# A change to a kernel

A Trainium2 kernel in Tile. Each change is traced through the code before it is run; then its result is given, and at the end why.

## The inputs

From the reference program:

~~~python
D_MODEL = 1024
BATCH = 1
SEQ = 2048
DEPTH = 1
D_INNER = 2 * D_MODEL
CONV_WIDTH = 4
EPS = 1e-6
LRU_WIDTH = D_INNER // 4
LRU_HEADS = 8
LRU_HEAD_DIM = LRU_WIDTH // LRU_HEADS
LRU_C = 8.0
HG_WIDTH = D_INNER // 4
HG_HEAD_DIM = 128
HG_HEADS = HG_WIDTH // HG_HEAD_DIM
HG_CHUNK = 64
SSD_WIDTH = D_INNER // 2
SSD_HEAD_DIM = 64
SSD_HEADS = SSD_WIDTH // SSD_HEAD_DIM
SSD_GROUPS = 2
SSD_STATE = 128
SSD_CHUNK = 128
SSD_CONV_DIM = SSD_WIDTH + 2 * SSD_GROUPS * SSD_STATE
SPLIT_SIZES = (LRU_WIDTH, LRU_WIDTH,
               HG_WIDTH, HG_WIDTH, HG_WIDTH, HG_WIDTH,
               SSD_WIDTH, SSD_CONV_DIM, SSD_HEADS)
N_IN = sum(SPLIT_SIZES)
kernel_name = "hybrid_rglru_hgrn2_ssd_parallel_heads"
_first_inputs = setup_inputs
_narrow_inputs = setup_inputs
~~~

The reference program's inputs, by name, type and shape:

~~~text
x: float32 [1, 2048, 1024]
c: float32 [1, 1024]
norm_w: float32 [1, 1024]
w_ada: float32 [1, 1024, 3072]
b_ada: float32 [1, 3072]
w_in: float32 [1, 1024, 5648]
lru_conv_w: float32 [1, 4, 512]
lru_conv_b: float32 [1, 512]
lru_wa: float32 [1, 8, 64, 64]
lru_ba: float32 [1, 8, 64]
lru_wx: float32 [1, 8, 64, 64]
lru_bx: float32 [1, 8, 64]
lru_lambda: float32 [1, 512]
hg_lb_logits: float32 [1, 512]
hg_norm_w: float32 [1, 512]
ssd_conv_w: float32 [1, 4, 1536]
ssd_conv_b: float32 [1, 1536]
ssd_dt_bias: float32 [1, 16]
ssd_a_log: float32 [1, 16]
ssd_d: float32 [1, 16]
ssd_norm_w: float32 [1, 1024]
w_out: float32 [1, 2048, 1024]
final_norm_w: float32 [1024]
~~~

## The kernel

This version passes the check below. Parts that the changes do not touch are left out, as marked.

~~~python
import itertools
from contextlib import ExitStack
import concourse.bass as bass
import concourse.tile as tile
from concourse import mybir
from concourse._compat import with_exitstack
F32 = mybir.dt.float32
F32R = mybir.dt.float32r
BF16 = mybir.dt.bfloat16
U8 = mybir.dt.uint8
AF = mybir.ActivationFunctionType
ALU = mybir.AluOpType
MUL, ADD, SUB, MAX, MIN = ALU.mult, ALU.add, ALU.subtract, ALU.max, ALU.min
PSUM = bass.MemoryType.PSUM
DRAM = bass.MemoryType.DRAM
P = 128
D = 1024
KT = D // P
T = 2048
TB = 512
NTB = T // TB
EPS = 1e-6
C_LX, C_LG, C_HQ, C_HF, C_HI, C_HG, C_SZ, C_SX, C_DT = (
    0, 512, 1024, 1536, 2048, 2560, 3072, 4096, 5632)
_COLS = {}
# ... lines 26 to 28 left out
                  ("hlb", 4), ("hnw", 4), ("scw", 48), ("scb", 12),
                  ("snw", 8), ("sd", 8)):
    _COLS[_name] = (_n, _w)
    _n += _w
NCOL = _n
NTMP = 32
NW = 8
PROG = ("X0 D0 w0 D1 D2 S0 U8 A0 Q0 U1 C0 D3 R0 W0 A1 U1 C1 H00 D4 A2 M00 C2 H01 w1 W1 D5 A3 M01 C3 H02 D6 A4 M02 C4 H03 X1 "
        "A5 M03 C5 H04 D7 A6 M04 C6 H05 S1 M05 H06 Q1 A7 R1 M06 C7 H10 H07 B K M10 H11 M11 H12 M07 H13 M12 H14 M13 "
        "H15 M14 H16 M15 H17 E M16 M17")
LW = 4
BW = (4, 1)
L0 = 0.01
@with_exitstack
def trunk(ctx, tc, x, x_t, w_mod, w_gate, w_in, w_out, wa, wx, cols, rows, ident_in,
          tri_in, masks_in, onehot_in, out):
    nc = tc.nc
    V, S, G, PE = nc.vector, nc.scalar, nc.gpsimd, nc.tensor
    cpool = ctx.enter_context(tc.tile_pool(name="cpool", bufs=1))
    dpool = ctx.enter_context(tc.tile_pool(name="dpool", bufs=1, space=DRAM))
    ps_mm = ctx.enter_context(tc.tile_pool(name="ps_mm", bufs=3, space=PSUM))
    ps_sc = ctx.enter_context(tc.tile_pool(name="ps_sc", bufs=2, space=PSUM))
    ps_oy = ctx.enter_context(tc.tile_pool(name="ps_oy", bufs=1, space=PSUM))
    ps_ms = ctx.enter_context(tc.tile_pool(name="ps_ms", bufs=2, space=PSUM))
    def bank(pool, tag, name, shape=(P, TB)):
        return pool.tile(list(shape), F32, tag=tag, name=name)
    def act(o, i, f, **kw):
        S.activation(o, i, f, **kw)
    def tt(e, o, a, b, op):
        e.tensor_tensor(o, a, b, op=op)
    def stt(o, a, s, b, op0, op1):
        V.scalar_tensor_tensor(o, a, s, b, op0=op0, op1=op1)
    ident = cpool.tile([P, P], F32, name="ident")
    nc.sync.dma_start(ident, ident_in)
    col = cpool.tile([P, NCOL], F32, name="col")
    nc.sync.dma_start(col, cols)
    def cc(name, i=0, n=1):
        s = _COLS[name][0]
        return col[:, s + i:s + i + n]
    ones = cpool.tile([P, P], F32, name="ones")
    V.memset(ones, 1.0)
    tri = cpool.tile([P, P], F32, name="tri")
    maskd = cpool.tile([P, 32], F32, name="maskd")
    masks = cpool.tile([P, 5, 32], U8, name="masks")
    rowp = cpool.tile([P, 32], F32, name="rowp")
    ohf = cpool.tile([P, 2, 8], F32, name="ohf")
    wab = cpool.tile([P, 2, 4, P], F32, name="wab")
    gsc = cpool.tile([P, 2, 8], F32, name="gsc")
    omlb = cpool.tile([P, 2, 4], F32, name="omlb")
    cpos = cpool.tile([P, 2, 4], F32, name="cpos")
    aneg = cpool.tile([P, 16], F32, name="aneg")
    cond = cpool.tile([P, 8], F32, name="cond")
    condz = cpool.tile([P, 8, 32], F32, name="condz")
    dhalf = cpool.tile([P, 8], F32, name="dhalf")
    halo = cpool.tile([P, 16, 3], F32, name="halo")
    lcar = cpool.tile([P, 4], F32, name="lcar")
    epsc = cpool.tile([P, 3], F32, name="epsc")
    ssq = cpool.tile([P, 3, 16], F32, name="ssq")
    rstd = cpool.tile([P, 3, 16], F32, name="rstd")
    yscr = [dpool.tile([4, P, 16, P], F32, name=f"yscr{i}") for i in range(NTB)]
    hp = ctx.enter_context(tc.tile_pool(name="hp", bufs=16))
    wp = ctx.enter_context(tc.tile_pool(name="wp", bufs=NW))
    tp = ctx.enter_context(tc.tile_pool(name="tp", bufs=2))
    ph1 = ExitStack()
    hpool = ph1.enter_context(tc.tile_pool(name="hpool", bufs=1))
    def tmp(name, shape=(P, TB), dt=F32, bufs=None):
        n = 1
        for d_ in shape[1:]:
            n *= d_
        if n * (2 if dt == BF16 else 4) >= 2048 and bufs is None:
            return tp.tile(list(shape), dt, tag="t", name=name, bufs=NTMP)
        kw = {} if bufs is None else {"bufs": bufs}
        return tp.tile(list(shape), dt, tag=name, name=name, **kw)
    def softplus(o, i, n, a_=None):
        e = tmp("sp_e", (P, n), bufs=1)
        w = tmp("sp_w", (P, n), bufs=1)
        z = tmp("sp_z", (P, n), bufs=1)
        p = tmp("sp_p", (P, n), bufs=1)
        stt(e, i, -1.0, i, MUL, MIN)
        (a_ or act)(e, e, AF.Exp)
        V.tensor_scalar(w, e, 2.0, None, op0=ADD)
        V.reciprocal(w, w)
# ... lines 111 to 113 left out
        V.tensor_scalar(p, w, ks[10], ks[9], op0=MUL, op1=ADD)
        for k in range(8, -1, -1):
            tt(V, p, p, w, MUL)
            V.tensor_scalar(p, p, ks[k], None, op0=ADD)
        stt(p, p, 2.0, z, MUL, MUL)
        stt(o, i, 0.0, p, MAX, ADD)
    def split(hi, lo, raw, eng=G, dep=None):
        after(S.activation(hi, raw, AF.Copy), None if eng is V else dep)
        after(eng.tensor_tensor(lo, raw, hi, op=SUB), dep if eng is V else None)
    NOSYNC = mybir.DependencyInfo(mybir.DependencyClass.NoSync, mybir.DependencyReason.DATA)
    def after(ins, name):
        if name is not None:
            tc.add_manual_dep(ins.ins, name, NOSYNC, reason="slot")
    last = [None]
    def sact(o, i, f, **kw):
        d_ = S.activation(o, i, f, **kw)
        after(d_, last[0])
        last[0] = d_.ins.name
    class Blocks:
        def __init__(self):
            self.todo, self.free, self.dep = [], NW, None
        def pump(self):
            while self.todo and self.todo[0].slots <= self.free:
                b = self.todo.pop(0)
                self.free -= b.slots
                b.load(self.dep)
        def retire(self, b, name):
            self.free += b.slots
            self.dep = name
            self.pump()
    blocks = Blocks()
    wts = {}
    class OBlock:
        slots = 2
        def __init__(self, k, pool=None, tag=None, dep=None):
            self.k, self.pool, self.tag = k, pool, tag
            if pool is wp:
                blocks.todo.append(self)
            else:
                self.load(dep)
        def load(self, dep):
            k, w = self.k, []
            for hl in range(2):
                if self.pool is not None:
                    t_ = self.pool.tile([P, D], F32R, tag=self.tag, name="wo")
                    w.append([t_[:, 0:TB], t_[:, TB:D]])
                else:
                    w.append([tmp("wo", (P, TB), F32R) for _ in range(2)])
            for nn in range(2):
                hi, lo = w[0][nn], w[1][nn]
                raw = tmp("rawo")
                d_ = nc.sync.dma_start(raw, w_out[k * P:(k + 1) * P, nn * TB:(nn + 1) * TB])
                after(d_, dep)
                if k >= 8:
                    act(hi, raw, AF.Copy, scale=cc("snw", k - 8))
# ... lines 169 to 172 left out
    class WBlock:
        slots = 2
        def __init__(self, c0, uses):
            self.c0, self.uses, self.raw = c0, uses, {}
            blocks.todo.append(self)
        def alloc(self):
            self.hl = [wp.tile([P, KT, P], F32R, tag="w", name="w") for _ in range(2)]
        def fetch(self, kh, dep=None):
            raw = self.raw[kh] = tmp("raw", (P, KT // 2, P))
            d_ = nc.sync.dma_start(raw, w_in[kh * 512:(kh + 1) * 512, self.c0:self.c0 + P]
                                   .rearrange("(k p) c -> p k c", p=P))
            after(d_, dep)
        def parts(self, kh, dep=None, e=G):
            ks = slice(4 * kh, 4 * kh + 4)
            split(self.hl[0][:, ks], self.hl[1][:, ks], self.raw[kh], e, dep)
        def load(self, dep):
            self.alloc()
            for kh in range(2):
                self.fetch(kh, dep)
                self.parts(kh)
        def used(self, name):
            self.uses -= 1
            if self.uses == 0:
                blocks.retire(self, name)
    class TBlock(WBlock):
        def alloc(self):
            self.hl = [Halves([None, None]), Halves([None, None])]
        def parts(self, kh, dep=None, e=G):
            hi, lo = [tmp("wt", (P, KT // 2, P), F32R) for _ in range(2)]
            self.hl[0].ts[kh], self.hl[1].ts[kh] = hi, lo
            split(hi, lo, self.raw[kh], e, dep)
        def used(self, name):
            pass
    class Halves:
        def __init__(self, ts):
            self.ts = ts
        def __getitem__(self, ix):
            return self.ts[ix[1] // 4][:, ix[1] % 4, :]
    class VBlock(WBlock):
        slots = 4
        def load(self, dep):
# ... lines 214 to 218 left out
            for kh in range(2):
                hi, lo = [wp.tile([P, KT // 2, 264], F32R, tag="w", name="vw") for _ in range(2)]
# ... lines 221 to 229 left out
    def load_x(tb, ts=None):
        r = []
        for k in range(KT):
            t_ = ts[k // 2][:, k % 2] if ts else tmp("xt")
            nc.sync.dma_start(t_, x_t[k * P:(k + 1) * P, tb * TB:(tb + 1) * TB])
            r.append(t_)
        return r
    def rsqrt_cols(st):
        sact(st, st, AF.Sqrt, scale=1.0 / D, bias=epsc[:, 0:1])
        V.reciprocal(st, st)
        return st
    def norm_stats(tb):
        st = tmp("xst", (P, 2, 4), bufs=2)
        for n in range(2):
            for i in range(4):
                r0 = tb * TB + i * P
                xr = tmp("xr")
                nc.sync.dma_start(xr, x[r0:r0 + P, n * TB:(n + 1) * TB])
                act(xr, xr, AF.Square, accum_out=st[:, n, i:i + 1])
        tt(V, st[:, 0], st[:, 0], st[:, 1], ADD)
        return st[:, 0]
    def norm_sum(xs, sqs):
        a = sqs[0][:, 0]
        for k in range(KT):
            sq = sqs[k // 2][:, k % 2]
            act(sq, xs[k], AF.Square)
            if k > 0:
                d_ = V.tensor_tensor(a, a, sq, op=ADD)
        return a, d_.ins.name
    def norm_cols(a):
        ps = bank(ps_ms, "ms", "ps_ss")
        for i in range(4):
            PE.matmul(ps[:, i:i + 1], a[:, i * P:(i + 1) * P], ones[:, 0:1], start=True, stop=True)
        st = tmp("xsc", (P, 4), bufs=2)
        sact(st, ps[:, 0:4], AF.Sqrt, scale=1.0 / D, bias=epsc[:, 0:1])
        V.reciprocal(st, st)
        return st
    def norm_rows(st):
        ps = bank(ps_ms, "ms", "ps_rb")
        for i in range(4):
            PE.matmul(ps[:, i * P:(i + 1) * P], st[:, i:i + 1].to_broadcast([P, P]), ident, start=True, stop=True)
        rb = tmp("rb")
        act(rb, ps, AF.Copy)
        return rb
    def h_pre(xs, rb, k):
        stt(xs[k], xs[k], gsc[:, 1, k:k + 1], rb, MUL, MUL)
    def h_tile(xs, k, dep=None):
        ht = hp.tile([P, 2, TB], F32R, tag="h", name="ht")
        d_ = S.activation(ht[:, 0], xs[k], AF.Identity, bias=gsc[:, 0, k:k + 1])
        after(d_, dep)
        stt(ht[:, 1], xs[k], gsc[:, 0, k:k + 1], ht[:, 0], ADD, SUB)
        return ht, d_.ins.name
    PASSES = ((0, 0), (0, 1), (1, 0))
    def proj_mm(ps, b, ht, k):
        for n, (wl, hl) in enumerate(PASSES):
            d_ = PE.matmul(ps, b.hl[wl][:, k, :], ht[:, hl, :], start=(k == 0 and n == 0),
                           stop=(k == KT - 1 and n == 2))
        return d_.ins.name
    def v_mm(ps, b, ht, k, c):
        for n, (hl, wl) in enumerate(PASSES):
            d_ = PE.matmul(ps[:, 0:264], ht[:, hl, c * P:(c + 1) * P], b.vw[k // 4][wl][:, k % 4, :],
                           start=(k == 0 and n == 0), stop=(k == KT - 1 and n == 2))
        return d_.ins.name
    h_use = {}
    def p_proj(b, hts, name, done):
        st = {}
        def piece(k):
            if k == 0:
                st["ps"] = bank(ps_mm, "mm", name)
            u = proj_mm(st["ps"], b, hts[k], k)
            h_use[id(hts[k])] = u
            if k == KT - 1:
                done(st["ps"])
                b.used(u)
        return [lambda k=k: piece(k) for k in range(KT)]
    def p_v(b, hts, v, dtr, p):
        st = {}
        def piece(c, k0):
            if k0 == 0:
                st["ps"] = bank(ps_mm, "mm", "ps_v")
            for k in (k0, k0 + 1):
                u = v_mm(st["ps"], b, hts[k], k, c)
            if k0 == KT - 2:
                v_out(st["ps"], v, dtr, p, c)
                b.used(u)
        return [lambda c=c, k=k: piece(c, k) for c in range(4) for k in range(0, KT, 2)]
    def v_out(ps, v, dtr, p, c):
        act(v[0][:, c], ps[:, 0:P], AF.Copy)
        act(v[1][:, c], ps[:, P:2 * P], AF.Copy)
        act(dtr[:, c, 8 * p:8 * p + 8], ps[:, 256:264], AF.Copy)
    def weave(pieces, branches):
        n = sum(c for _, c in branches)
# ... lines 322 to 335 left out
    VBL, WBL = [], []
# ... lines 337 to 340 left out
    for half in range(2):
        for p in range(2):
            if half == 0 and p == 0:
                WBL += [WBlock(C_HF, 2), WBlock(C_HQ, 2), TBlock(C_HG, 2)]
                blocks.todo.clear()
                blocks.free -= 4
            VBL.append(VBlock(p, 8))
            for h in (2 * p, 2 * p + 1):
                for c0 in (C_HF, C_HQ, C_HG):
                    if half == 1 or h > 0:
                        WBL.append(WBlock(c0 + h * P, 2))
        for g in range(2):
            for n in range(2):
                WBL.append(WBlock(C_SX + 1024 + 256 * n + g * P, 2))
            for j in range(4):
                WBL.append(WBlock(C_SX + (4 * g + j) * P, 2))
                WBL.append(WBlock(C_SZ + (4 * g + j) * P, 2))
        for i in range(4):
            WBL.append(WBlock(C_LX + i * P, 2))
            WBL.append(WBlock(C_LG + i * P, 2))
    for k in (4, 5, 10, 11):
        OBlock(k, wp, "w")
    mas, mws = {}, {}
    def mod_dma(j):
        mws[j] = []
        for q in range(4):
            wt = tmp("wta", (P, 2, 2 * P))
            nc.sync.dma_start(wt, w_mod[j, :, q * TB:(q + 1) * TB].rearrange("p (k c) -> p k c", k=2))
            mws[j].append(wt)
    def mod_mm(j):
        psm = bank(ps_ms, "ms", "psm")
        for k in range(KT):
            r = k % 4
            PE.matmul(psm[32 * r:32 * r + 32, 0:2 * P], condz[:, k, :], mws[j][k // 2][:, k % 2],
                      start=k < 4, stop=k >= 4)
        mas[j] = tmp("macc")
        act(mas[j][:, 0:2 * P], psm[:, 0:2 * P], AF.Copy)
    def mod_col(j):
        ma = mas.pop(j)
        psm = bank(ps_ms, "ms", "psm")
        for i in range(2):
            PE.matmul(psm[:, i:i + 1], ma[:, i * P:(i + 1) * P], ones[:, 0:1], start=True, stop=True)
        stt(gsc[:, 1, j:j + 1], psm[:, 1:2], 1.0, cc("b_scale", j), ADD, ADD)
        tt(V, gsc[:, 1, j:j + 1], gsc[:, 1, j:j + 1], cc("norm_w", j), MUL)
        tt(V, gsc[:, 0, j:j + 1], psm[:, 0:1], cc("b_shift", j), ADD)
    G.memset(wab, 0.0)
    G.memset(halo, 0.0)
    G.memset(lcar, 0.0)
    tc_pe = tc.manual_schedule(engines={mybir.EngineType.PE})
    tc_pe.__enter__()
    sel = hpool.tile([P, 2, 8], F32R, name="sel")
    def consts(dep):
        mf = tmp("mf", (P, 6, 32), bufs=1)
        for d_, s_ in ((mf, masks_in), (ohf, onehot_in), (tri, tri_in)):
            after(nc.sync.dma_start(d_, s_), dep)
        for gi, wsrc in ((0, wa), (1, wx)):
            for hh in range(2):
                after(nc.sync.dma_start(wab[hh * 64:(hh + 1) * 64, gi, :, hh * 64:(hh + 1) * 64],
                                        wsrc.rearrange("(t two) i j -> two i t j", two=2)[hh]), dep)
        after(nc.sync.dma_start(rowp, rows[0:1, 0:32].to_broadcast([P, 32])), dep)
        V.tensor_copy(maskd, mf[:, 0])
        V.tensor_copy(masks, mf[:, 1:6])
        V.tensor_copy(sel, ohf)
    def early():
        e4 = tmp("e4", (P, 4), bufs=1)
        p4 = tmp("p4", (P, 4), bufs=1)
        cs4 = tmp("cs4", (P, 4), bufs=1)
        tt(V, e4, cc("hlb", 0, 4), cc("hlb", 0, 4), MAX)
        tt(V, e4, cc("hlb", 0, 4), e4, SUB)
        sact(e4, e4, AF.Exp)
        V.reciprocal(p4, e4)
        tt(V, p4, e4, p4, MUL)
        V.tensor_copy(cs4, p4)
        tt(V, omlb[:, 0], cs4, p4, SUB)
        V.tensor_scalar(omlb[:, 1], omlb[:, 0], -1.0, 1.0, op0=MUL, op1=ADD)
        V.tensor_scalar(e4, cc("lam", 0, 4), -1.0, None, op0=MUL)
        softplus(cpos[:, 1], e4, 4, sact)
        V.tensor_scalar(cpos[:, 1], cpos[:, 1], 8.0, None, op0=MUL)
        V.tensor_scalar(cpos[:, 0], cpos[:, 1], -1.0, None, op0=MUL)
        V.tensor_scalar(dhalf, cc("sd", 0, 8), 0.5, None, op0=MUL)
# ... lines 421 to 424 left out
    for h in range(4):
        st = hpool.tile([P, P], F32, name=f"hst{h}")
        hst.append(st)
    for j in range(8):
        sst.append(hpool.tile([P, P], F32, name=f"sst{j}"))
    ssb = hpool.tile([P, 8, P], F32, name="ssb")
    G.memset(ssb, 0.0)
    def conv(ps, wi, wname, bname, i):
        raw = tmp("craw", (P, TB + 3))
        act(raw[:, 0:3], halo[:, wi, :], AF.Copy)
        act(raw[:, 3:], ps, AF.Copy)
        a = tmp("cacc")
        act(a, ps, AF.Identity, scale=cc(wname, 4 * i + 3), bias=cc(bname, i))
        act(halo[:, wi, :], ps[:, TB - 3:TB], AF.Copy)
        for k in range(3):
            stt(a, raw[:, k:k + TB], cc(wname, 4 * i + k), a, MUL, ADD)
        return a, raw[:, 0:TB]
    def put_y(tb, kt, y):
        nc.scalar.dma_start(yscr[tb][:, :, kt, :].rearrange("t p n -> p t n"),
                          y.rearrange("p (t n) -> p t n", n=P))
    def stats(acc, fam, tb):
        yield
        pq = bank(ps_ms, "ms", "pq")
        for i in range(4):
            PE.matmul(pq[:, i:i + 1], acc[:, i * P:(i + 1) * P], ones[:, 0:1], start=True, stop=True)
        act(ssq[:, fam, 4 * tb:4 * tb + 4], pq[:, 0:4], AF.Copy)
        yield
    evac = [None]
    def hg_f(ps_f, h):
        f = tmp("hg_f")
        K = tmp("hg_k")
        after(S.activation(f, ps_f, AF.Sigmoid), evac[0])
        act(K, ps_f, AF.Sigmoid, scale=-1.0)
        V.tensor_scalar(f, f, omlb[:, 1, h:h + 1], omlb[:, 0, h:h + 1], op0=MUL, op1=ADD)
        return f, K
    def hg_q(ps_q, f, h):
        QQ = tmp("hg_q", (P, 2, TB), bufs=4)
        q = QQ[:, 0]
        after(S.activation(q, ps_q, AF.Sigmoid), evac[0])
        stt(q, q, omlb[:, 1, h:h + 1], ps_q, MUL, MUL)
        tt(G, QQ[:, 1], q, f, MUL)
        return QQ
    def hg_g(ps_g, h):
        gs = tmp("hg_g")
        after(S.activation(gs, ps_g, AF.Sigmoid), evac[0])
        stt(gs, gs, cc("hnw", h), ps_g, MUL, MUL)
        return gs
    def hgrn(h, tbs, fq, vs, acc, first):
# ... lines 473 to 477 left out
        def blocks32(out, mv, rs=range(4), w=32, sh=0):
            for n in range(2):
                for c in range(4):
                    for r in rs:
                        o = c * P + 32 * r
                        PE.matmul(out(n, c, r), Ks[n][:, o:o + 32], mv[n][..., o + sh:o + sh + 32],
                                  start=True, stop=True)
        def at(bk, slot):
            return lambda n, c, r: bk[32 * r:32 * r + 32, slot, 4 * n + c]
        def pick(li, src):
            V.copy_predicated(sq, masks[:, li, :].unsqueeze(1).to_broadcast(B8), src)
        for li in range(7):
# ... lines 490 to 501 left out
            elif li == 3:
                b2 = bank(ps_sc, "sc", "ps_sB", (P, 2, 8, 32))
                blocks32(at(b2, 0), Qs)
                pick(1, b1[:, 0])
# ... lines 506 to 508 left out
            elif li == 5:
                b3 = bank(ps_sc, "sc", "ps_sB", (P, 2, 8, 32))
                blocks32(at(b3, 0), Qs, (0, 2), 32, 32)
                pick(3, b2[:, 0])
# ... lines 513 to 516 left out
                for r in (0, 2):
                    act(ssb[32 * r:32 * r + 32, :, 32 * r + 32:32 * r + 64], b3[32 * r:32 * r + 32, 0], AF.Copy)
            else:
                pC = bank(ps_ms, "ms", "ps_sC", (P, 8, 64))
                for n in range(2):
                    for c in range(4):
                        o = c * P
                        PE.matmul(pC[0:64, 4 * n + c], Ks[n][:, o:o + 64], Qs[n][:, o + 64:o + P],
                                  start=True, stop=True)
                act(ssb[0:64, :, 64:P], pC[0:64], AF.Copy)
            yield LW
            for n in range(2):
                Qv = Qs[n].rearrange("p (b two m) -> p b two m", two=2, m=m)
                Kv = Ks[n].rearrange("p (b two m) -> p b two m", two=2, m=m)
                Tv = Tm[n].rearrange("p (b two) -> p b two", two=2)
                tt(V, Qv[:, :, 1, :], Qv[:, :, 1, :], Tv[:, :, 0:1].to_broadcast([P, nb, m]), MUL)
                tt(V if li < 2 else G, Kv[:, :, 0, :], Kv[:, :, 0, :],
                   Tv[:, :, 1:2].to_broadcast([P, nb, m]), MUL)
                Tn = tmp(f"hg_t{li}", (P, nb), bufs=2)
                tt(V, Tn, Tv[:, :, 0], Tv[:, :, 1], MUL)
                Tm[n] = Tn
        kts = []
        for n in range(2):
            pk = bank(ps_ms, "ms", "ps_kt", (P, 4, P))
            for c in range(4):
                PE.transpose(pk[:, c], Ks[n][:, c * P:(c + 1) * P], ident)
            kt = tmp("hg_kt", (P, 4, P))
            act(kt, pk, AF.Copy)
            kts.append(kt)
        yield 2
        pkvs = []
        for n, tb in enumerate(tbs):
            pkv = bank(ps_ms, "ms", "ps_kv", (P, 4, P))
            for c in range(4):
                PE.matmul(pkv[:, c], kts[n][:, c], vs[tb][:, c], start=True, stop=True)
            pkvs.append(pkv)
        yield 2
        st = hst[h]
        for n, tb in enumerate(tbs):
            v, gs, f, pkv = vs[tb], GS[n], Fs[n], pkvs[n]
            po = bank(ps_oy, "oy", "ps_o", (P, 4, P))
            for c in range(4):
                ci = 4 * tb + c
                PE.matmul(po[:, c], v[:, c], ssb[:, 4 * n + c], start=True, stop=ci == 0)
                if ci == 0:
                    V.tensor_copy(st, pkv[:, c])
                else:
                    PE.matmul(po[:, c], st, Qs[n][:, c * P:(c + 1) * P], start=False, stop=True)
                    if ci < 4 * NTB - 1:
                        stt(st, st, Tm[n][:, c:c + 1], pkv[:, c], MUL, ADD)
                if c < 3:
                    yield
            pof = po.rearrange("p c n -> p (c n)")
            if not first:
                act(f, pof, AF.Square)
                tt(G, acc[tb], acc[tb], f, ADD)
            else:
                act(acc[tb], pof, AF.Square)
            tt(V, gs, pof, gs, MUL)
            put_y(tb, 4 + h, gs)
            yield
    HGW = 7 * LW + 12
    crs = {}
    def ssd_bc(g, tb, B2, C2, da, r):
        pt = bank(ps_ms, "ms", "ps_bt", (P, 4, P))
        for c in range(4):
            PE.transpose(pt[:, c], B2[:, c * P:(c + 1) * P], ident)
        bt = tmp("s_btok", (P, 4, P))
        act(bt, pt, AF.Copy)
        yield
        pg = bank(ps_ms, "ms", "ps_g", (P, 4, P))
        for c in range(4):
            PE.matmul(pg[:, c], B2[:, c * P:(c + 1) * P], C2[:, c * P:(c + 1) * P], start=True, stop=True)
        gm = tmp("s_gm", (P, 4, P))
        tt(V, gm, pg, tri.unsqueeze(1).to_broadcast([P, 4, P]), MUL)
        yield
        if g == 0:
            crs[tb] = ssd_cr(da)
        r[tb] = (bt, gm, C2, crs[tb])
        yield
    def ssd_dt(tb, dtr, r):
        xr = tmp("d_x", (P, 4, 16), bufs=1)
        tt(V, xr, dtr, rowp[:, 0:16].unsqueeze(1).to_broadcast([P, 4, 16]), ADD)
        dt = xr
        softplus(dt.rearrange("p c h -> p (c h)"), xr.rearrange("p c h -> p (c h)"), 64)
        da = tmp("d_a", (P, 4, 16))
        tt(V, da, dt, aneg.unsqueeze(1).to_broadcast([P, 4, 16]), MUL)
        dc = da
        pc = bank(ps_ms, "ms", "ps_cum", (P, 2, 64))
        PE.matmul(pc[:, 0], tri, dc.rearrange("p c h -> p (c h)"), start=True, stop=True)
        PE.matmul(pc[:, 1], ones, dc.rearrange("p c h -> p (c h)"), start=True, stop=True)
        d = tmp("d_all", (P, 4, 64))
        cum, dtp, ew, et = (d[:, i] for i in range(4))
        V.tensor_copy(cum, pc[:, 0])
        tt(V, ew, pc[:, 1], cum, SUB)
        act(ew, ew, AF.Exp)
        act(et, pc[:, 1], AF.Exp)
        V.tensor_scalar(dtp, dt.rearrange("p c h -> p (c h)"), 0.125, None, op0=MUL)
        r[tb] = (d, da)
        yield
    def ssd_cr(da):
        dag = tmp("d_g", (P, 4, P))
        G.memset(dag, 0.0)
        for n in range(4):
            V.tensor_copy(dag[:, :, 32 * n:32 * n + 8], da[:, :, 8 * (n // 2):8 * (n // 2) + 8])
        pr = bank(ps_ms, "ms", "ps_cr", (P, 4, P))
        for c in range(4):
            PE.matmul(pr[:, c], dag[:, c], tri, start=True, stop=True)
        cr = tmp("d_cr", (P, TB), F32R)
        prf = pr.rearrange("p c n -> p (c n)")
        V.tensor_copy(cr, prf)
        for o in (32, 96):
            tt(V, cr[o:o + 8], prf[o:o + 8], cr[o:o + 8], SUB)
        return cr
    def ssd_x(i, ps_x):
        a, t = conv(ps_x, 4 + i, "scw", "scb", i)
        act(t, a, AF.Tanh, scale=0.5)
        stt(a, t, 1.0, a, ADD, MUL)
        return a
    def ssd_a(g, j, tb, x2, bcg, d, r):
        bt, gm, C2, cr = bcg[tb]
        i = 4 * g + j
        h0 = 2 * i
        cum, dtp, ew = (d[:, n].rearrange("p (c h) -> p c h", h=16) for n in range(3))
        px = bank(ps_ms, "ms", "ps_xtr", (P, 4, 2, 64))
        pxf = px.rearrange("p c h n -> p c (h n)")
        for c in range(4):
            PE.transpose(pxf[:, c], x2[:, c * P:(c + 1) * P], ident)
        Ms, Cs = [], []
        xdt = tmp("s_xdt", (P, 4, 2, 64))
        tt(V, xdt, px, dtp[:, :, h0:h0 + 2].unsqueeze(3).to_broadcast([P, 4, 2, 64]), MUL)
        xw = tmp("s_xw", (P, 4, 2, 64))
        tt(G, xw, xdt, ew[:, :, h0:h0 + 2].unsqueeze(3).to_broadcast([P, 4, 2, 64]), MUL)
        for hh in range(2):
            pb = bank(ps_sc, "sc", "ps_bcr", (P, 4, P))
            PE.matmul(pb.rearrange("p c n -> p (c n)"), sel[:, g, 2 * j + hh:2 * j + hh + 1].to_broadcast([P, P]), cr,
                      start=True, stop=True)
            m = tmp("s_m", (P, 4, P))
            for c in range(4):
                V.tensor_scalar(m[:, c], pb[:, c], cum[:, c, h0 + hh:h0 + hh + 1], 0.0, op0=SUB, op1=MIN)
            ce = tmp("s_ce")
            act(ce, pb.rearrange("p c n -> p (c n)"), AF.Exp)
            act(m, m, AF.Exp)
            tt(V, m, m, gm, MUL)
            tt(G, ce, ce, C2, MUL)
            Ms.append(m)
            Cs.append(ce)
            r[tb] = (xdt, xw, Ms, Cs)
            yield
    def ssd_b(g, j, tbs, xz, bcg, dts, acc, r):
        i = 4 * g + j
        h0 = 2 * i
        sv, prev = {}, None if tbs[0] == 0 else sst[i]
        for tb in tbs:
            bt, xw = bcg[tb][0], r[tb][1]
            et = dts[tb][0][:, 3].rearrange("p (c h) -> p c h", h=16)
            pkv = bank(ps_ms, "ms", "ps_bx", (P, 4, 2, 64))
            for c in range(4):
                PE.matmul(pkv[:, c].rearrange("p h n -> p (h n)"), bt[:, c],
                          xw[:, c].rearrange("p h n -> p (h n)"), start=True, stop=True)
            new = tmp("s_st", (P, 4, P))
            sv[tb] = [prev] + [new[:, c] for c in range(3)]
            for c in range(4):
                ci = 4 * tb + c
                if ci == 4 * NTB - 1:
                    break
                nx = sst[i] if ci == 2 * NTB - 1 else new[:, c]
                if ci == 0:
                    V.tensor_copy(nx, pkv[:, c].rearrange("p h n -> p (h n)"))
                    continue
                for hh in range(2):
                    hs = slice(64 * hh, 64 * hh + 64)
                    stt(nx[:, hs], sv[tb][c][:, hs], et[:, c, h0 + hh:h0 + hh + 1], pkv[:, c, hh], MUL, ADD)
            prev = new[:, 3]
            yield BW[0]
        pys = {}
        for n, tb in enumerate(tbs):
            xdt, xw, Ms, Cs = r[tb]
            pool, tag = ((ps_oy, "oy"), (ps_ms, "ms"))[n]
            py = pys[tb] = bank(pool, tag, "ps_y", (P, 4, P))
            for c in range(4):
                for hh in range(2):
                    PE.matmul(py[64 * hh:64 * hh + 64, c], xdt[:, c, hh], Ms[hh][:, c], start=True,
                              stop=sv[tb][c] is None)
                for hh in range(2):
                    if sv[tb][c] is None:
                        break
                    PE.matmul(py[64 * hh:64 * hh + 64, c], sv[tb][c][:, 64 * hh:64 * hh + 64],
                              Cs[hh][:, c * P:(c + 1) * P], start=False, stop=True)
        for tb in tbs:
            x2, z, py = xz[0, tb], xz[1, tb], pys[tb]
            y = x2
            stt(y, x2, dhalf[:, i:i + 1], py.rearrange("p c n -> p (c n)"), MUL, ADD)
            tt(G, y, y, z, MUL)
            if j == 0:
                act(acc[tb], y, AF.Square)
            else:
                act(z, y, AF.Square)
                tt(G, acc[tb], acc[tb], z, ADD)
            put_y(tb, 8 + i, y)
        yield 2 * BW[1]
    def ssd_z(ps_z):
        z = tmp("s_z")
        act(z, ps_z, AF.Tanh, scale=0.5)
        stt(z, z, 1.0, ps_z, ADD, MUL)
        return z
    def lru_g(ps_g):
        gs = tmp("l_gs")
        sact(gs, ps_g, AF.Sigmoid)
        tt(V, gs, gs, ps_g, MUL)
        return gs
    def lru(i, tbs, xa, gs, l0=L0):
        r, ig = {}, {}
        for n, tb in enumerate(tbs):
            pool, tag = ((ps_sc, "sc"), (ps_ms, "ms"))[n if l0 < 1 else 0]
            pr, pi = bank(pool, tag, "ps_r"), bank(pool, tag, "ps_i")
            PE.matmul(pr, wab[:, 0, i, :], xa[tb][0], start=True, stop=True)
            PE.matmul(pi, wab[:, 1, i, :], xa[tb][0], start=True, stop=True)
            r[tb] = tmp("l_r")
            sact(r[tb], pr, AF.Sigmoid, bias=cc("lba", i))
            ig[tb] = tmp("l_i")
            sact(ig[tb], pi, AF.Sigmoid, bias=cc("lbx", i))
# ... lines 739 to 742 left out
        for tb in tbs:
# ... lines 744 to 750 left out
        for tb in tbs:
            sact(xa[tb][1], xa[tb][1], AF.Sqrt)
        for tb in tbs:
# ... lines 754 to 761 left out
    def gate_calc(n):
        gt = tmp("gate")
        gate.append(gt)
        for k in range(KT):
            wt = tmp("wtg")
            nc.sync.dma_start(wt, w_gate[k * P:(k + 1) * P, n * TB:(n + 1) * TB])
            if k == 0:
                V.tensor_scalar(gt, wt, cond[:, 0:1], None, op0=MUL)
            else:
                stt(gt, wt, cond[:, k:k + 1], gt, MUL, ADD)
            if k % 2 == 1:
                yield
    def gate_rows():
        for n in range(2):
            br = tmp("br")
            nc.sync.dma_start(br, rows[0:1, 32 + D + n * TB:32 + D + (n + 1) * TB].to_broadcast([P, TB]))
            pg = bank(ps_sc, "sc", "ps_gate")
            PE.matmul(pg, ones, gate[n], start=True, stop=True)
            tt(V, gate[n], pg, br, ADD)
        yield
    def norm_gen(xs, st):
        rb = norm_rows(rsqrt_cols(st))
        yield
        for k in range(KT):
            h_pre(xs, rb, k)
            if k % 4 == 3:
                yield
    def some(g, n):
        for w_ in itertools.islice(g, n):
            yield w_
    def gap():
        yield
    def h_build(tb, xs, hts, dep):
        for k in range(KT):
            hts[k] = h_tile(xs, k, dep[k] if dep else None)[0]
            yield
    NG = 3
# ... lines 799 to 803 left out
    FAMS = (1, 2, 3, 0)
    units = [(gi, f) for gi in range(len(groups)) for f in FAMS]
    yys, oos = {}, {}
    def fetch(u, lo=G):
        gi, fam = units[u]
        for t in groups[gi]:
            yr = tmp("yr", (P, 4, P))
            nc.sync.dma_start(yr, yscr[t // 4][t % 4, :, 4 * fam:4 * fam + 4, :])
            yy = [tmp("yy", (P, 4, P), F32R) for _ in range(2)]
            act(yy[0], yr, AF.Copy)
            tt(lo, yy[1], yr, yy[0], SUB)
            yys[u, t] = yy
    HTS = {}
    vit, wit = iter(VBL), iter(WBL)
    pend = []
    def run(pieces, branches=()):
        weave(pieces, list(branches))
    xs_next, xst = None, {}
    for half in range(2):
        tbs = (2 * half, 2 * half + 1)
        dtr = {tb: tmp("dtr", (P, 4, 16)) for tb in tbs}
        acc = {tb: tmp("acc") for tb in tbs}
        dts = {}
        for p in range(2):
# ... lines 828 to 831 left out
            def d_f(h, tb):
                return lambda ps: fq.__setitem__((h, tb), hg_f(ps, h))
            def d_q(h, tb):
                return lambda ps: fq.__setitem__((h, tb), fq[h, tb] + (hg_q(ps, fq[h, tb][0], h),))
            def d_g(h, tb):
                return lambda ps: fq.__setitem__((h, tb), fq[h, tb] + (hg_g(ps, h),))
            def pv(tb):
                return p_v(vb, HTS[tb], vs[tb], dtr[tb], p)
            def pf(w, h, tb):
                return p_proj(w, HTS[tb], "ps_f", d_f(h, tb))
            def pq_(w, h, tb):
                return p_proj(w, HTS[tb], "ps_q", d_q(h, tb))
            def pg(w, h, tb):
                return p_proj(w, HTS[tb], "ps_g", d_g(h, tb))
            h = 2 * p
            if half == 0 and p == 0:
# ... lines 848 to 853 left out
                sqs = [[hp.tile([P, 2, TB], F32, tag="h", name="xsq") for _ in range(4)] for _ in tbs]
                x0s = [wp.tile([P, 2, TB], F32, tag="w", name="xt") for _ in range(4)]
                for op_ in PROG.split():
# ... lines 857 to 884 left out
                    elif o_ == "U":
                        pu = bank(ps_ms, "ms", "warm", (P, 4, P))
                        for _ in range(ar[0]):
                            PE.matmul(pu, ones, ones.unsqueeze(1).to_broadcast([P, 4, P]), start=True, stop=True)
                    elif o_ == "K":
                        consts(u_)
# ... lines 891 to 905 left out
            else:
                if p == 0:
                    g_ = pend[0][0]
                    run(pv(tbs[0]) + pf(wf, h, tbs[0]) + pq_(wq, h, tbs[0]),
                        [(some(g_, 1), L0), (norm_gen(xs_next, xst[1]), 3),
                         (h_build(tbs[1], xs_next, HTS[tbs[1]], hdep[tbs[1]]), 8), (some(g_, 9), 3)] + pend[1:])
                    run(pv(tbs[1]) + pf(wf, h, tbs[1]) + pq_(wq, h, tbs[1]) + pg(wg, h, tbs[0]) + pg(wg, h, tbs[1]))
                else:
                    ps_ = pv(tbs[0]) + pv(tbs[1])
                    for w, f in ((wf, pf), (wq, pq_), (wg, pg)):
                        for tb in tbs:
                            ps_ += f(w, h, tb)
                    run(ps_, pend)
            if half == 1 or p == 1:
                first = []
            pend = [(hgrn(h, tbs, {tb: fq[h, tb] for tb in tbs}, {tb: vs[tb][0] for tb in tbs}, acc, h == 0), HGW)]
            h += 1
            ps_ = first
            for f in (pf, pq_, pg):
                w = next(wit)
                for tb in tbs:
                    ps_ += f(w, h, tb)
            run(ps_, pend)
            pend = [(hgrn(h, tbs, {tb: fq[h, tb] for tb in tbs}, {tb: vs[tb][1] for tb in tbs}, acc, False), HGW)]
        if half == 0:
            act(aneg, rowp[:, 16:32], AF.Exp)
            V.tensor_scalar(aneg, aneg, -1.0, None, op0=MUL)
        dt_ = [(ssd_dt(tb, dtr[tb], dts), 1) for tb in tbs]
        st_ = [(stats(acc[tb], 0, tb), 2) for tb in tbs]
        pend = dt_ + pend + st_
        late = []
        for g in range(2):
            bc, bcg, ps_ = {}, {}, []
            for n in range(2):
                w = next(wit)
                for tb in tbs:
                    ps_ += p_proj(w, HTS[tb], "ps_bc",
                                  lambda ps, n=n, tb=tb: bc.__setitem__((n, tb), ssd_x(8 + 2 * n + g, ps)))
            run(ps_, pend)
            pend = [(ssd_bc(g, tb, bc[0, tb], bc[1, tb], dts[tb][1], bcg), 3) for tb in tbs] + late
            late = []
            acc = {tb: tmp("acc") for tb in tbs}
            for j in range(4):
                if half == 0 and g == 1 and j in (1, 2):
                    xst[j - 1] = norm_stats(1 + j)
                xz, ps_ = {}, []
                w = next(wit)
                for tb in tbs:
                    ps_ += p_proj(w, HTS[tb], "ps_x",
                                  lambda ps, tb=tb, xz=xz, i=4 * g + j: xz.__setitem__((0, tb), ssd_x(i, ps)))
                w = next(wit)
                for tb in tbs:
                    ps_ += p_proj(w, HTS[tb], "ps_z", lambda ps, tb=tb, xz=xz: xz.__setitem__((1, tb), ssd_z(ps)))
                run(ps_, pend)
                sr = {}
                pend = [(ssd_a(g, j, tb, xz[0, tb], bcg, dts[tb][0], sr), 2) for tb in tbs]
                pend += [(gap(), 1)]
                pend += [(ssd_b(g, j, tbs, xz, bcg, dts, acc, sr), 2 * BW[0] + 2 * BW[1])]
            late = [(stats(acc[tb], 1 + g, tb), 2) for tb in tbs]
        hdep = {}
        for i in range(4):
            xa, gs = {}, {}
            wx_, wg = next(wit), next(wit)
            def px(tb):
                return p_proj(wx_, HTS[tb], "ps_lx", lambda ps: xa.__setitem__(tb, conv(ps, i, "lcw", "lcb", i)))
            def pgl(tb):
                return p_proj(wg, HTS[tb], "ps_lg", lambda ps: gs.__setitem__(tb, lru_g(ps)))
            if i == 2 and half == 0:
                xs_ = load_x(2)
                pend += [(norm_gen(xs_, xst[0]), 3)]
            if i in (1, 2) and half == 1:
                pend += [(gate_calc(i - 1), 4)]
            if i < 3:
                run(px(tbs[0]) + px(tbs[1]) + pgl(tbs[0]) + pgl(tbs[1]), pend)
            else:
                run(px(tbs[0]) + pgl(tbs[0]), pend)
                hb = []
                if half == 0:
# ... lines 984 to 993 left out
            l0 = 5 if i == 3 and half == 1 else 2 if i == 2 and half == 0 else L0
            pend = [(lru(i, tbs, xa, gs, l0), 3 + l0)] + late
            late = []
    ph1.close()
    act(rstd[:, 0, :], ssq[:, 0, :], AF.Sqrt, scale=1.0 / 512, bias=epsc[:, 0:1])
    act(rstd[:, 1:3, :], ssq[:, 1:3, :], AF.Sqrt, scale=1.0 / 512, bias=epsc[:, 1:2])
    V.reciprocal(rstd, rstd)
    fw = [tmp("fw") for _ in range(2)]
    for n in range(2):
        nc.sync.dma_start(fw[n], rows[0:1, 32 + n * TB:32 + (n + 1) * TB].to_broadcast([P, TB]))
    op = ctx.enter_context(tc.tile_pool(name="op", bufs=2))
    def unit(u):
# ... lines 1006 to 1009 left out
        def mm(k4, t, n):
# ... lines 1011 to 1023 left out
            if fam == 1:
                act(on, ps, AF.Copy, scale=rstd[:, 0, t:t + 1])
            elif fam == 0:
                tt(V, on, ps, on, ADD)
            else:
                stt(on, ps, rstd[:, fam - 1, t:t + 1], on, MUL, ADD)
        if len(grp) > 1:
            r = [lambda k4=k4, t=t, n=n: mm(k4, t, n) for k4 in range(4) for t in grp for n in range(2)]
# ... lines 1032 to 1034 left out
    def finish(t):
        ss = tmp("ss", (P, 2))
        for n in range(2):
            xr = tmp("xr")
            nc.sync.dma_start(xr, x[t * P:(t + 1) * P, n * TB:(n + 1) * TB])
            o = oos[t][n]
            tt(V, o, o, gate[n], MUL)
            tt(V, o, o, xr, ADD)
            act(xr, o, AF.Square, accum_out=ss[:, n:n + 1])
        tt(V, ss[:, 0:1], ss[:, 0:1], ss[:, 1:2], ADD)
        act(ss[:, 0:1], ss[:, 0:1], AF.Sqrt, scale=1.0 / D, bias=epsc[:, 0:1])
        V.reciprocal(ss[:, 0:1], ss[:, 0:1])
        for n in range(2):
            o = oos[t][n]
            stt(o, o, ss[:, 0:1], fw[n], MUL, MUL)
            nc.gpsimd.dma_start(out[t * P:(t + 1) * P, n * TB:(n + 1) * TB], o)
    CUTS = ((0, 0, TB), (1, 0, TB // 2), (1, TB // 2, TB // 2))
    def last_unit(u):
# ... lines 1053 to 1055 left out
        for n in range(2):
            xr = tmp("xr")
            nc.sync.dma_start(xr, x[t * P:(t + 1) * P, n * TB:(n + 1) * TB])
            tt(G, oos[t][n], oos[t][n], gate[n], MUL)
            tt(G, oos[t][n], oos[t][n], xr, ADD)
        def mm(ci, k4):
# ... lines 1062 to 1081 left out
            else:
                act(ss[:, 2:3], ss[:, 2:3], AF.Sqrt, scale=1.0 / D, bias=ss[:, 3:4])
                V.reciprocal(ss[:, 2:3], ss[:, 2:3])
                act(of, of, AF.Copy, scale=ss[:, 2:3])
                stt(oos[t][1], oos[t][1], ss[:, 2:3], fw[1], MUL, MUL)
                nc.scalar.dma_start(out[t * P:(t + 1) * P, 0:TB], of)
                nc.sync.dma_start(out[t * P:(t + 1) * P, TB:D], oos[t][1])
        return [lambda ci=ci, k4=k4: mm(ci, k4) for ci in range(3) for k4 in range(4)]
    for u in range(len(units)):
# ... lines 1091 to 1093 left out
        if u == 0:
            weave(pcs, pend)
            for k in (12, 13, 14, 15):
                OBlock(k, hp, "h", h_use[id(HTS[3][2 * (k - 12) + 1])])
            OBlock(0, op, "wo")
        elif u == 1:
            weave(pcs, [(gate_rows(), 1)])
            OBlock(1)
            OBlock(2)
            OBlock(3)
        else:
            for f in pcs:
                f()
        if units[u][1] == FAMS[-1] and u + 1 < len(units):
            for t in groups[units[u][0]]:
                finish(t)
    tc_pe.__exit__(None, None, None)
_INS = ["x", "x_t", "w_mod", "w_gate", "w_in", "w_out", "wa", "wx", "cols", "rows", "ident", "tri", "masks", "onehot"]
def _arrays(inp):
    import numpy as np
    g = {k: np.asarray(v) for k, v in inp.items()}
    def colmaj(v):
        return np.ascontiguousarray(v.reshape(-1, P).T)
    def taps(w):
        k, n = w.shape
        return w.reshape(k, n // P, P).transpose(2, 1, 0).reshape(P, -1)
    b = g["b_ada"][0]
    parts = dict(norm_w=colmaj(g["norm_w"][0]), b_shift=colmaj(b[0:D]), b_scale=colmaj(b[D:2 * D]),
                 c=colmaj(g["c"][0]), lcw=taps(g["lru_conv_w"][0]), lcb=colmaj(g["lru_conv_b"][0]),
                 lba=colmaj(g["lru_ba"][0].reshape(-1)), lbx=colmaj(g["lru_bx"][0].reshape(-1)),
                 lam=colmaj(g["lru_lambda"][0]), hlb=colmaj(g["hg_lb_logits"][0]),
                 hnw=colmaj(g["hg_norm_w"][0]), scw=taps(g["ssd_conv_w"][0]),
                 scb=colmaj(g["ssd_conv_b"][0]), snw=colmaj(g["ssd_norm_w"][0]),
                 sd=colmaj(np.repeat(g["ssd_d"][0], 64)))
    cols = np.concatenate([parts[n] for n in _COLS], axis=1)
    rows = np.concatenate([g["ssd_dt_bias"][0], g["ssd_a_log"][0], g["final_norm_w"], b[2 * D:]])[None]
    i = np.arange(P)
    masks = np.zeros((P, 6, 32), np.float32)
    s_, t_ = (i % 32)[:, None], np.arange(32)[None, :]
    masks[:, 0, :] = s_ == t_
    for li in range(5):
        m = 1 << li
        masks[:, li + 1, :] = ((t_ // m) % 2 == 1) & (s_ // m == t_ // m - 1)
    onehot = np.zeros((P, 2, 8), np.float32)
    for n in range(4):
        onehot[32 * n + np.arange(8), n // 2, np.arange(8)] = 1.0
    wada = g["w_ada"][0]
    w_mod = wada[:, :2 * D].reshape(8, P, 2, 8, P).transpose(3, 1, 0, 2, 4).reshape(8, P, 2048)
    r = dict(x=g["x"][0], x_t=g["x"][0].T, w_mod=w_mod, w_gate=wada[:, 2 * D:], w_in=g["w_in"][0], w_out=g["w_out"][0],
             wa=g["lru_wa"][0], wx=g["lru_wx"][0], cols=cols, rows=rows,
             ident=np.eye(P, dtype=np.float32),
             tri=(i[:, None] <= i[None, :]).astype(np.float32), masks=masks, onehot=onehot)
    return {k: np.ascontiguousarray(v) for k, v in r.items()}
def build(arrays):
    import concourse.bacc as bacc
    nc = bacc.Bacc("TRN2", target_bir_lowering=False, num_devices=1)
    args = [nc.dram_tensor(f"in_{n}", arrays[n].shape, mybir.dt.from_np(arrays[n].dtype),
                           kind="ExternalInput").ap() for n in _INS]
    out = nc.dram_tensor("out_0", (T, D), F32, kind="ExternalOutput").ap()
    with tile.TileContext(nc, schedule_with_timeline_sim=True) as tc:
        trunk(tc, *args, out)
    return nc
def kernel(**inputs):
    from concourse.bass_utils import run_bass_kernel_spmd
    arrays = _arrays(inputs)
    nc = build(arrays)
    r = run_bass_kernel_spmd(nc, [{f"in_{n}": arrays[n] for n in _INS}], core_ids=[0])
    return r.results[0]["out_0"].reshape(1, T, D)
~~~

## The check

Each version is built for the chip and then run in the instruction-level simulator with its race detector on. The run must end, and the outputs must be finite and agree with the reference within bounds. A version can fail by a data race, a semaphore race, a deadlock, NaN or inf, wrong values, a read of memory that it has not written, or a refusal by the build. The simulator fills memory that was never written with NaN and refuses most reads of bytes that still belong to an earlier tile. Tile gives a tile its slot at its first write; tiles of one tag take their slots in the order in which the code first writes them, while other ready work may be reordered; a deadlock over slots is found when the kernel is built. The race detector takes semaphore waits and drains, with what follows from them, as order. Queue order serves between TensorE's matmuls and transposes, except in the row-tile case below; on another engine it does not order a compute instruction's write after an earlier compute instruction's read, whatever the distance. It also counts as data races, when nothing orders them, two engines on one PSUM bank and 32-partition quadrant, reads included; two matmuls from different row tiles of one tiling mode into one bank and quadrant; and two Pool instructions in which different Q7 cores both read or both write the same 16 partitions, the cores being counted from each operand's start partition. A wait on an engine's compute instruction covers its earlier compute instructions. Most reads of SBUF or PSUM bytes last written under another tensor's name are refused, padding included.

## Change 1, to the kernel above

~~~diff
--- before.py
+++ after.py
@@ -41,7 +41,7 @@
 L0 = 0.01
 @with_exitstack
 def trunk(ctx, tc, x, x_t, w_mod, w_gate, w_in, w_out, wa, wx, cols, rows, ident_in,
-          tri_in, masks_in, onehot_in, out):
+          tri_in, masks_in, out):
     nc = tc.nc
     V, S, G, PE = nc.vector, nc.scalar, nc.gpsimd, nc.tensor
     cpool = ctx.enter_context(tc.tile_pool(name="cpool", bufs=1))
@@ -71,7 +71,6 @@
     maskd = cpool.tile([P, 32], F32, name="maskd")
     masks = cpool.tile([P, 5, 32], U8, name="masks")
     rowp = cpool.tile([P, 32], F32, name="rowp")
-    ohf = cpool.tile([P, 2, 8], F32, name="ohf")
     wab = cpool.tile([P, 2, 4, P], F32, name="wab")
     gsc = cpool.tile([P, 2, 8], F32, name="gsc")
     omlb = cpool.tile([P, 2, 4], F32, name="omlb")
@@ -85,6 +84,7 @@
     epsc = cpool.tile([P, 3], F32, name="epsc")
     ssq = cpool.tile([P, 3, 16], F32, name="ssq")
     rstd = cpool.tile([P, 3, 16], F32, name="rstd")
+    crd = [dpool.tile([16, TB], F32, name=f"crd{i}") for i in range(NTB)]
     yscr = [dpool.tile([4, P, 16, P], F32, name=f"yscr{i}") for i in range(NTB)]
     hp = ctx.enter_context(tc.tile_pool(name="hp", bufs=16))
     wp = ctx.enter_context(tc.tile_pool(name="wp", bufs=NW))
@@ -388,10 +388,9 @@
     G.memset(lcar, 0.0)
     tc_pe = tc.manual_schedule(engines={mybir.EngineType.PE})
     tc_pe.__enter__()
-    sel = hpool.tile([P, 2, 8], F32R, name="sel")
     def consts(dep):
         mf = tmp("mf", (P, 6, 32), bufs=1)
-        for d_, s_ in ((mf, masks_in), (ohf, onehot_in), (tri, tri_in)):
+        for d_, s_ in ((mf, masks_in), (tri, tri_in)):
             after(nc.sync.dma_start(d_, s_), dep)
         for gi, wsrc in ((0, wa), (1, wx)):
             for hh in range(2):
@@ -400,7 +399,6 @@
         after(nc.sync.dma_start(rowp, rows[0:1, 0:32].to_broadcast([P, 32])), dep)
         V.tensor_copy(maskd, mf[:, 0])
         V.tensor_copy(masks, mf[:, 1:6])
-        V.tensor_copy(sel, ohf)
     def early():
         e4 = tmp("e4", (P, 4), bufs=1)
         p4 = tmp("p4", (P, 4), bufs=1)
@@ -576,7 +574,6 @@
             put_y(tb, 4 + h, gs)
             yield
     HGW = 7 * LW + 12
-    crs = {}
     def ssd_bc(g, tb, B2, C2, da, r):
         pt = bank(ps_ms, "ms", "ps_bt", (P, 4, P))
         for c in range(4):
@@ -591,8 +588,8 @@
         tt(V, gm, pg, tri.unsqueeze(1).to_broadcast([P, 4, P]), MUL)
         yield
         if g == 0:
-            crs[tb] = ssd_cr(da)
-        r[tb] = (bt, gm, C2, crs[tb])
+            ssd_cr(tb, da)
+        r[tb] = (bt, gm, C2)
         yield
     def ssd_dt(tb, dtr, r):
         xr = tmp("d_x", (P, 4, 16), bufs=1)
@@ -607,34 +604,38 @@
         PE.matmul(pc[:, 1], ones, dc.rearrange("p c h -> p (c h)"), start=True, stop=True)
         d = tmp("d_all", (P, 4, 64))
         cum, dtp, ew, et = (d[:, i] for i in range(4))
-        V.tensor_copy(cum, pc[:, 0])
-        tt(V, ew, pc[:, 1], cum, SUB)
+        V.tensor_scalar(cum, pc[:, 0], -1.0, None, op0=MUL)
+        tt(V, ew, pc[:, 1], cum, ADD)
         act(ew, ew, AF.Exp)
         act(et, pc[:, 1], AF.Exp)
         V.tensor_scalar(dtp, dt.rearrange("p c h -> p (c h)"), 0.125, None, op0=MUL)
         r[tb] = (d, da)
         yield
-    def ssd_cr(da):
+    def ssd_cr(tb, da):
         dag = tmp("d_g", (P, 4, P))
         G.memset(dag, 0.0)
-        for n in range(4):
-            V.tensor_copy(dag[:, :, 32 * n:32 * n + 8], da[:, :, 8 * (n // 2):8 * (n // 2) + 8])
+        V.tensor_copy(dag[:, :, 0:16], da)
         pr = bank(ps_ms, "ms", "ps_cr", (P, 4, P))
         for c in range(4):
             PE.matmul(pr[:, c], dag[:, c], tri, start=True, stop=True)
-        cr = tmp("d_cr", (P, TB), F32R)
-        prf = pr.rearrange("p c n -> p (c n)")
-        V.tensor_copy(cr, prf)
-        for o in (32, 96):
-            tt(V, cr[o:o + 8], prf[o:o + 8], cr[o:o + 8], SUB)
-        return cr
+        cr = tmp("d_cr")
+        act(cr[0:16], pr.rearrange("p c n -> p (c n)")[0:16], AF.Copy)
+        nc.sync.dma_start(crd[tb], cr[0:16])
+    def ssd_cb(i, tb):
+        r = []
+        for hh in range(2):
+            cb = tmp("s_cb")
+            h_ = 2 * i + hh
+            nc.sync.dma_start(cb, crd[tb][h_:h_ + 1, :].to_broadcast([P, TB]))
+            r.append(cb)
+        return r
     def ssd_x(i, ps_x):
         a, t = conv(ps_x, 4 + i, "scw", "scb", i)
         act(t, a, AF.Tanh, scale=0.5)
         stt(a, t, 1.0, a, ADD, MUL)
         return a
-    def ssd_a(g, j, tb, x2, bcg, d, r):
-        bt, gm, C2, cr = bcg[tb]
+    def ssd_a(g, j, tb, x2, bcg, d, cbs, r):
+        bt, gm, C2 = bcg[tb]
         i = 4 * g + j
         h0 = 2 * i
         cum, dtp, ew = (d[:, n].rearrange("p (c h) -> p c h", h=16) for n in range(3))
@@ -648,16 +649,12 @@
         xw = tmp("s_xw", (P, 4, 2, 64))
         tt(G, xw, xdt, ew[:, :, h0:h0 + 2].unsqueeze(3).to_broadcast([P, 4, 2, 64]), MUL)
         for hh in range(2):
-            pb = bank(ps_sc, "sc", "ps_bcr", (P, 4, P))
-            PE.matmul(pb.rearrange("p c n -> p (c n)"), sel[:, g, 2 * j + hh:2 * j + hh + 1].to_broadcast([P, P]), cr,
-                      start=True, stop=True)
-            m = tmp("s_m", (P, 4, P))
+            m = cbs[tb][hh].rearrange("p (c n) -> p c n", n=P)
+            ce = tmp("s_ce")
+            act(ce, cbs[tb][hh], AF.Exp)
             for c in range(4):
-                V.tensor_scalar(m[:, c], pb[:, c], cum[:, c, h0 + hh:h0 + hh + 1], 0.0, op0=SUB, op1=MIN)
-            ce = tmp("s_ce")
-            act(ce, pb.rearrange("p c n -> p (c n)"), AF.Exp)
-            act(m, m, AF.Exp)
-            tt(V, m, m, gm, MUL)
+                act(m[:, c], m[:, c], AF.Exp, bias=cum[:, c, h0 + hh:h0 + hh + 1])
+            stt(m, m, 1.0, gm, MIN, MUL)
             tt(G, ce, ce, C2, MUL)
             Ms.append(m)
             Cs.append(ce)
@@ -958,7 +955,8 @@
                     ps_ += p_proj(w, HTS[tb], "ps_z", lambda ps, tb=tb, xz=xz: xz.__setitem__((1, tb), ssd_z(ps)))
                 run(ps_, pend)
                 sr = {}
-                pend = [(ssd_a(g, j, tb, xz[0, tb], bcg, dts[tb][0], sr), 2) for tb in tbs]
+                cbs = {tb: ssd_cb(4 * g + j, tb) for tb in tbs}
+                pend = [(ssd_a(g, j, tb, xz[0, tb], bcg, dts[tb][0], cbs, sr), 2) for tb in tbs]
                 pend += [(gap(), 1)]
                 pend += [(ssd_b(g, j, tbs, xz, bcg, dts, acc, sr), 2 * BW[0] + 2 * BW[1])]
             late = [(stats(acc[tb], 1 + g, tb), 2) for tb in tbs]
@@ -1108,7 +1106,7 @@
             for t in groups[units[u][0]]:
                 finish(t)
     tc_pe.__exit__(None, None, None)
-_INS = ["x", "x_t", "w_mod", "w_gate", "w_in", "w_out", "wa", "wx", "cols", "rows", "ident", "tri", "masks", "onehot"]
+_INS = ["x", "x_t", "w_mod", "w_gate", "w_in", "w_out", "wa", "wx", "cols", "rows", "ident", "tri", "masks"]
 def _arrays(inp):
     import numpy as np
     g = {k: np.asarray(v) for k, v in inp.items()}
@@ -1134,15 +1132,12 @@
     for li in range(5):
         m = 1 << li
         masks[:, li + 1, :] = ((t_ // m) % 2 == 1) & (s_ // m == t_ // m - 1)
-    onehot = np.zeros((P, 2, 8), np.float32)
-    for n in range(4):
-        onehot[32 * n + np.arange(8), n // 2, np.arange(8)] = 1.0
     wada = g["w_ada"][0]
     w_mod = wada[:, :2 * D].reshape(8, P, 2, 8, P).transpose(3, 1, 0, 2, 4).reshape(8, P, 2048)
     r = dict(x=g["x"][0], x_t=g["x"][0].T, w_mod=w_mod, w_gate=wada[:, 2 * D:], w_in=g["w_in"][0], w_out=g["w_out"][0],
              wa=g["lru_wa"][0], wx=g["lru_wx"][0], cols=cols, rows=rows,
              ident=np.eye(P, dtype=np.float32),
-             tri=(i[:, None] <= i[None, :]).astype(np.float32), masks=masks, onehot=onehot)
+             tri=(i[:, None] <= i[None, :]).astype(np.float32), masks=masks)
     return {k: np.ascontiguousarray(v) for k, v in r.items()}
 def build(arrays):
     import concourse.bacc as bacc
~~~

### Trace

1. The diff, in order.
 - `trunk` loses the `onehot_in` argument, and `ohf` goes from cpool.
 - `crd`: four DRAM tiles [16, 512], names `crd0` to `crd3`.
 - `sel` (hpool) goes, with the `ohf` DMA and its copy in `consts`.
 - `crs` goes; `ssd_bc` calls `ssd_cr(tb, da)`, and `r[tb]` becomes a triple.
 - `ssd_dt`: `cum` is stored negated, and `ew` is formed by ADD.
 - `ssd_cr`: `dag[:, :, 0:16]` takes all 16 heads; `cr` is F32, written on partitions 0:16 by ScalarE from the "ms" bank, then sent to `crd[tb]`.
 - `ssd_cb` is new: two broadcast DMAs into `s_cb` tiles (tag "t").
 - `ssd_a`: the "sc" bank and its matmul go; `m` is a view of the `s_cb` tile; the clamp moves to after the Exp.
 - The call site builds `cbs` after `run`. `_INS` and `_arrays` drop the one-hot.

2. Argument order. `trunk(tc, *args, out)` takes args in `_INS` order: x, x_t, w_mod, w_gate, w_in, w_out, wa, wx, cols, rows, ident, tri, masks. The signature ends `ident_in, tri_in, masks_in, out`. That is 13 inputs and out on both sides, so they line up. The printed lines keep no use of `ohf`, `sel` or `crs`, and `ssd_a` unpacks `bt, gm, C2` as three. `ssd_b` uses `bcg[tb][0]`, which is still `bt`.

3. The sign of `cum`. `pc[:, 0]` is the inclusive sum over s <= t. `cum = -pc0`, then `tt(V, ew, pc[:, 1], cum, ADD)` gives total minus sum, the old value. Each VectorE instruction has one PSUM input, as the Trainium skill's PSUM page requires. The other reader, `ssd_a`, uses `cum` only as the Exp bias, so the argument is `cr[t] - sum[s]`, which the old SUB formed.

4. Rows of `cr`. `dag` is [128, 4, 128]; the G memset zeroes all of it, and V then writes columns 0:16 from `da` [128, 4, 16]. The shapes agree, and Tile tracks the overlap between the two engines. `PE.matmul(pr[:, c], dag[:, c], tri)` gives row h, column t as the sum of da[s, h] over s <= t. Row 0 is head 0 and row 15 is head 15. `h_ = 2 * i + hh` covers 0, 1 for i=0; 6, 7 for i=3; 14, 15 for i=7. The row slice `h_:h_ + 1` stays within 16. Column order c*128+t matches `m`'s view `(c n)`. Values were previously hi plus lo in float32r; now plain float32, which is no coarser.

5. Who writes `crd[tb]` before it is read? `ssd_cr` runs in `ssd_bc` when `g == 0`, as a branch of the `run` at g=0, j=0. `cbs` is built after that `run` returns. Does the weave exhaust its branches? Its body is partly left out, but the next `run` indexes `bcg[tb]`, which `ssd_bc` sets after the `ssd_cr` call, so the write is traced first. `act(cr[0:16], ...)`, then the DMA of `cr[0:16]`, then `ssd_cb`: Tile sees read-after-write on the SBUF tile and on the DRAM tile. The Trainium skill's DMA page says that the queue alone does not order two such DMAs; the order here is the semaphore wait that Tile emits for the dependency, the relation by which `yscr` is written and fetched. For g=1, the same `crd[tb]` is read again with no new write. Half 1 uses tb 2 and 3, so no DRAM tile is rewritten. Rows 0:16 are wholly written, and partitions 16:127 of `cr` are never read.

6. The new ScalarE sequence. `act(ce, cbs[tb][hh], AF.Exp)` reads the tile; four in-place Exps then write 128-column pieces. That is a write after an earlier read on one engine, where queue order does not count. Tile records the overlap by tile access history and emits the wait, and it handles WAR as it does RAW. The `stt` on V follows as RAW on `m`. The bias is `cum[:, c, h:h+1]`, a [128, 1] SBUF operand, legal for ACTIVATE. A DMA that refills the slot later waits for the release, which depends on every accessor of the tile.

7. The clamp. Old: exp(min(a, 0)) * gm; new: min(exp(a), 1) * gm. For t >= s, a is at most 0 up to rounding, so both agree. For t < s, a is positive and gm is 0 there because `tri` is 0. Can Exp overflow? It needs a > 88 within a 128-step chunk, depending on dt and exp(a_log), whose input draws are not printed. Even then the engine gives +inf, `min(inf, 1)` is 1, and 1 * 0 is 0; the min comes before the product, so no inf * 0 arises. The output stays finite. Only a check on intermediate infinities would object, and the stated check names outputs; this remains the residual risk. `stt(m, m, 1.0, gm, MIN, MUL)` has both tensors in SBUF starting at partition 0.

8. Slots of tag "t", 32 of them. Every full tile here is 2048 bytes (the conv raw 2060). Old peak in one j, roughly: acc 2, bt/gm/C2 6, cr 2, xz 4, the next xz 4, xdt and xw 4, m 4, ce 4, state 2. New: `s_cb` takes m's four places, and the two `cr` tiles are freed once their DMA is done instead of living through both g. So the late peak falls by two. Only before ssd_a is the count higher, by 4 - 2 = 2, at about 16, well below the peak. Are first writes in code order? The four DMAs precede the next `run`'s tiles. No cycle is visible.

9. The sync queue. The store of `crd` waits for ScalarE, and the `cb` loads wait for the store. Could weight loads behind them starve PE? The store's ancestors are traced earlier, and the matmul for `pr` needs `dag` and `tri` only. Tracing order is a valid order, so this costs time, not progress.

10. PSUM. "sc" loses two banks' worth of use per call and gains none. `pr` on "ms" now has one reader, ScalarE on partitions 0:16, and Tile orders it against the writes. Bank rotation is unaffected.

11. Weighing: no certain fault was found. The riskiest access is the broadcast read of `crd[tb]`, closed by `nc.sync.dma_start(crd[tb], cr[0:16])` being traced in the earlier weave. The remaining doubts are an intermediate overflow in the Exp above the diagonal, and slot pressure from tiles in left-out lines. The forecast is a pass.

Verdict before the run: it passes the check (chance of passing: 77 in 100).

### Result

The version produced NaN or inf.

~~~text
NonfiniteError: dt.float32@s_cb_3669_set:[[512, 128], [1, 128]]_acted has 7196 nonfinite elements, 43.9208984375%
~~~

## Trying a fix

Step 7 found it: the 128 by 128 `s_cb` piece is `m[:, c]` after Exp, and 7196 of 16384 is below the 8128 places with t < s. The simulator refuses the infinity itself. A repair can clamp the exponent at 0 before Exp.

~~~diff
--- before.py
+++ after.py
@@ -654,6 +654,7 @@
             act(ce, cbs[tb][hh], AF.Exp)
             for c in range(4):
-                act(m[:, c], m[:, c], AF.Exp, bias=cum[:, c, h0 + hh:h0 + hh + 1])
-            stt(m, m, 1.0, gm, MIN, MUL)
+                V.tensor_scalar(m[:, c], m[:, c], cum[:, c, h0 + hh:h0 + hh + 1], 0.0, op0=ADD, op1=MIN)
+            act(m, m, AF.Exp)
+            tt(V, m, m, gm, MUL)
             tt(G, ce, ce, C2, MUL)
             Ms.append(m)
~~~

ADD with the negated `cum`, then MIN with 0.0, leaves no positive argument, so Exp stays at or below 1. No tile or bank is added. The in-place VectorE write follows the ScalarE read for `ce`, an overlap that Tile orders. The build already passed its slot search, though the changed order could matter. A later fault, hidden until now, is the main doubt. Chance of passing: 88 in 100.

The patched version passed the check.

The pass confirms that a clamp ahead of Exp removes the refusal; the patched version was not run on a chip. The patch cures the fault, since no Exp argument in `m` can now exceed 0. It gives up the part of the change that put the difference into ScalarE's `bias` and the clamp after Exp: VectorE again forms both in four `tensor_scalar` calls. The DRAM broadcast and the removal of the one-hot stay.

## Why change 1 failed

The deciding rule comes from the message: the simulator refuses a non-finite activation result, even where the next instruction is meant to clamp it. Before the change, `op0=SUB, op1=MIN` ahead of the Exp protected these lines.

On a chip (not run) the code's arithmetic points to no harm: in `stt(m, m, 1.0, gm, MIN, MUL)` the minimum of inf and 1 is 1, which is then multiplied by zero.

The trace in hindsight. Step 7 reached the right place and closed it wrongly. It wrote "Only a check on intermediate infinities would object, and the stated check names outputs". The check's text also lists "NaN or inf" as a failure by itself, without limiting it to the outputs. So inf inside `m` had to be counted as a possible failure, whatever the minimum did next.

The size of the argument was left as unprinted. Yet the replaced line clamped with `op1=MIN` at 0.0 before Exp, and a chunk adds up to 127 steps of `da` where t < s. That was enough to rate overflow as the leading risk instead of a residue in step 11. Step 11 also misplaces it "above the diagonal": with s on partitions and t on columns, the region t < s lies below the diagonal. The patched version puts the clamp back ahead of Exp.

Step 8's "about 16" before `ssd_a` was not a full count: it passes over the printed `raw` tiles that `WBlock.fetch` takes from tag "t", and parts of the other users are left out; it did not decide the case.

To carry over. When a clamp moves from before an Exp to after it, bound the Exp's argument over every element, masked ones included. An inf in the intermediate tile fails this check even if the next instruction removes it.
